# A change to a kernel

A Trainium2 kernel in raw Bass. Each change is traced through the code before it is run; then its result is given, and at the end why.

## The inputs

From the reference program:

~~~python
D_MODEL = 1024
BATCH = 1
SEQ = 1024
DEPTH = 1
DEC_BATCH = 8
DEC_SEQ = 16
PAST_LEN = 512
CHUNK = 64
N_MEM = 256
FOX_HEAD_DIM = 64
FOX_HEADS = D_MODEL // 128
FOX_WIDTH = FOX_HEADS * FOX_HEAD_DIM
POOL_WINDOWS = (2, 4, 8, 16)
POOL_GROUPS = 4
POOL_WIDTH = D_MODEL // 2
POOL_GROUP_DIM = POOL_WIDTH // POOL_GROUPS
POOL_HIST = 15
MEM_HEADS = 4
MEM_WIDTH = D_MODEL // 2
MEM_HEAD_DIM = MEM_WIDTH // MEM_HEADS
N_BRANCH = 3
D_FF = 4 * D_MODEL
Q_BLOCK = 128
EPS = 1e-6
FORGET_BIAS = 2.0
SPLIT_SIZES = (FOX_WIDTH, FOX_WIDTH, FOX_WIDTH, FOX_HEADS, POOL_WIDTH, MEM_WIDTH, N_BRANCH * D_MODEL)
IN_DIM = 3 * FOX_WIDTH + FOX_HEADS + POOL_WIDTH + MEM_WIDTH + N_BRANCH * D_MODEL
kernel_name = 'fox_pool_memory_hybrid_stream_step'
_drawn_inputs = setup_inputs
def setup_inputs(seed: int = 0) -> dict:
    key = jax.random.key(seed)
    ks = jax.random.split(key, 24)
    def nrm(k, shape, scale=1.0):
        return scale * jax.random.normal(k, shape, jnp.float32)
    D = D_MODEL
    return {
        'x_prompt': nrm(ks[0], (BATCH, SEQ, D)),
        'x_sample': nrm(ks[1], (DEC_BATCH, DEC_SEQ, D)),
        'mem_prompt': nrm(ks[2], (BATCH, N_MEM, D)),
        'cache_fox_k': nrm(ks[3], (DEPTH, DEC_BATCH, PAST_LEN, FOX_HEADS, FOX_HEAD_DIM)),
        'cache_fox_v': nrm(ks[4], (DEPTH, DEC_BATCH, PAST_LEN, FOX_HEADS, FOX_HEAD_DIM)),
        'cache_fox_logf': jax.nn.log_sigmoid(FORGET_BIAS + nrm(ks[5], (DEPTH, DEC_BATCH, PAST_LEN, FOX_HEADS), 0.5)),
        'cache_pool': nrm(ks[6], (DEPTH, DEC_BATCH, POOL_HIST, POOL_WIDTH)),
        'cache_mem_k': nrm(ks[7], (DEPTH, DEC_BATCH, N_MEM, MEM_HEADS, MEM_HEAD_DIM)),
        'cache_mem_v': nrm(ks[8], (DEPTH, DEC_BATCH, N_MEM, MEM_HEADS, MEM_HEAD_DIM)),
        'g_attn': 1.0 + nrm(ks[9], (DEPTH, D), 0.1),
        'w_in': nrm(ks[10], (DEPTH, D, IN_DIM), D ** -0.5),
        'b_f': FORGET_BIAS + nrm(ks[11], (DEPTH, FOX_HEADS), 0.1),
        'w_pool': nrm(ks[12], (DEPTH, POOL_GROUPS, POOL_GROUP_DIM, POOL_GROUP_DIM), POOL_GROUP_DIM ** -0.5),
        's_pool': 1.0 + nrm(ks[13], (DEPTH, POOL_WIDTH), 0.1),
        'g_mem': 1.0 + nrm(ks[14], (DEPTH, D), 0.1),
        'w_mkv': nrm(ks[15], (DEPTH, D, 2 * MEM_WIDTH), D ** -0.5),
        'w_br_fox': nrm(ks[16], (DEPTH, FOX_WIDTH, D), FOX_WIDTH ** -0.5),
        'w_br_pool': nrm(ks[17], (DEPTH, POOL_WIDTH, D), POOL_WIDTH ** -0.5),
        'w_br_mem': nrm(ks[18], (DEPTH, MEM_WIDTH, D), MEM_WIDTH ** -0.5),
        'w_out': nrm(ks[19], (DEPTH, D, D), D ** -0.5),
        'g_mlp': 1.0 + nrm(ks[20], (DEPTH, D), 0.1),
        'w_up': nrm(ks[21], (DEPTH, D, D_FF), D ** -0.5),
        'w_down': nrm(ks[22], (DEPTH, D_FF, D), D_FF ** -0.5),
        'g_final': 1.0 + nrm(ks[23], (D,), 0.1),
    }
def setup_inputs(seed=0):
    import zlib
    import numpy as np
    out = dict(_drawn_inputs(seed))
    spreads = {}
    factors = {}
    for name, (base, spread) in spreads.items():
        noise = np.random.default_rng([zlib.crc32(name.encode()), seed]).standard_normal(out[name].shape)
        drawn = base * np.exp(spread * noise) if base else spread * noise
        out[name] = __import__('jax').numpy.asarray(drawn.astype(out[name].dtype))
    for name, factor in factors.items():
        out[name] = (out[name] * factor).astype(out[name].dtype)
    return out
~~~

## The kernel

This version passes the check below. Parts that the changes do not touch are left out, as marked.

~~~python
from contextlib import ExitStack
from dataclasses import dataclass
import concourse.bass as bass
from concourse import mybir
ALU = mybir.AluOpType
ACT = mybir.ActivationFunctionType
F32 = mybir.dt.float32
F32R = mybir.dt.float32r
AX_X = mybir.AxisListType.X
P = 128
BIG = 2.0 ** 127
EPS = 1e-6
COMBOS = ((0, 0), (0, 1), (1, 0))
@dataclass
class Step:
# ... lines 16 to 20 left out
    blocks: int
    e: int
    halves: int
def encoder_program(nc, x_prompt, x_sample, mem_prompt, cache_fox_k, cache_fox_v, cache_fox_logf, cache_pool,
# ... lines 25 to 29 left out
    SEQ = x_prompt.shape[1]
    NB, NQ = x_sample.shape[0], x_sample.shape[1]
    PAST = cache_fox_k.shape[2]
    FH, FD = cache_fox_k.shape[3], cache_fox_k.shape[4]
# ... lines 34 to 39 left out
    KT = D // P
    BT = FW // P
    QT = SEQ // P
# ... lines 43 to 80 left out
    def add(kind, i, j=0, src=None, kt=KT, blocks=3, halves=None, hi=0, c=-1):
        last = plan[-1] if plan else None
        b = last.b + last.blocks if last else 0
# ... lines 84 to 87 left out
        plan.append(Step(kind, i, j, c, b, blocks, e, halves or (2 * blocks if kt == KT else blocks)))
        splits.append(hi)
    splits = []
    weights += [(win[:, :, C_F:C_F + P], KT), (win[:, :, C_U:C_U + P], KT)]
    for j in range(3):
        add("forget", 0, j, blocks=1, halves=2, c=0)
        add("u", 0, j, blocks=1, halves=2, c=1)
    FIRST = len(plan)
    for g, ns in enumerate(((0, 1, 2), (3, 4, 5), (6, 7))):
        for n in ns:
            add("memkv", n, src=wmkv[:, :, (n % 2) * MH * MD + (n // 2) * P:(n % 2) * MH * MD + (n // 2 + 1) * P],
                blocks=1, halves=1)
            if n:
                add("memturn", n - 1, blocks=1, halves=1)
        add("u", g + 1, src=win[:, :, C_U + (g + 1) * P:C_U + (g + 2) * P])
    add("memturn", 2 * MH - 1, blocks=1, halves=1)
# ... lines 104 to 109 left out
    for p in range(BT):
        add("q", p, src=win[:, :, p * P:(p + 1) * P], hi=3)
        add("k", p, src=win[:, :, FW + p * P:FW + (p + 1) * P], hi=3)
        add("v", p, src=win[:, :, 2 * FW + p * P:2 * FW + (p + 1) * P])
        add("kturn", p, halves=3)
        add("vturn", p, halves=3, hi=3)
# ... lines 116 to 126 left out
    for it in range(NCH + 1):
# ... lines 128 to 130 left out
        if it == NCH:
            for j in range(3):
                for n in range(KT):
                    add("last", j, n, blocks=1, halves=1)
# ... lines 135 to 138 left out
    over = {s.c: s.b + s.blocks for s in plan if s.c >= 0}
# ... lines 140 to 142 left out
    for n, what in enumerate(("neg", "plus", "logf", "scan", "turn", "tok", "cs")):
# ... lines 144 to 178 left out
    with ExitStack() as ctx:
        def sem(name):
            return ctx.enter_context(nc.semaphore(name))
        ps = ctx.enter_context(nc.psum_tensor("ps", [P, 8, 512], F32))
# ... lines 183 to 185 left out
        def tensor(name, shape, at, dt=F32):
            size = 4
            for n in shape[1:]:
                size *= n
            assert at % 32 == 0 and at + size <= SIZE, (name, at, size)
            return nc.alloc_sbuf_tensor_at(name, shape, dt, offset=BASE + at)
# ... lines 192 to 195 left out
            return [tensor(f"{name}_hi", shape, at, F32R), tensor(f"{name}_lo", shape, at + size, F32R)]
        A_AT, X_AT, W_AT = 0, 8 * KT * T, 8 * KT * T + 8 * BT * T
        C_AT = W_AT + 6 * 4 * KT * P
        A = parts("act", [P, KT, T], A_AT)
        X = parts("branch", [P, BT, T], X_AT)
        x_raw = tensor("branch_raw", [P, BT, T], X_AT + 4 * BT * T)
        w_raw = [tensor(f"w_raw{k}", [P, KT, P], W_AT + 4096 * k) for k in range(2)]
        W = [parts(f"w{k}", [P, KT, P], W_AT + 8192 + 8192 * k) for k in range(2)]
        ident = tensor("ident", [P, P], C_AT)
        ident_r = tensor("ident_r", [P, P], C_AT + 512, F32R)
        causal_r = tensor("causal_r", [P, P], C_AT + 1024, F32R)
        mask_new = tensor("mask_new", [P, NQ], C_AT + 1600)
        eps_t = tensor("eps_t", [P, 1], C_AT + 1664)
        s_col = tensor("s_col", [P, BT], C_AT + 1696)
        g_col = tensor("g_col", [P, KT], C_AT + 1728)
        cnt_col = tensor("cnt_col", [P, 16], C_AT + 1760)
        small = tensor("small", [P, 20], C_AT + 1824)
        MX, NM, SUM, RC = [[small[:, 4 * i + k:4 * i + k + 1] for k in range(4)] for i in range(4)]
        PAD = small[:, 16:17]
        R_AT = C_AT + 2176
        R2_AT = R_AT + 44544
# ... lines 217 to 222 left out
        ME = [tensor(f"memn_{x}", [P, KT, NMEM], X_AT + 4 * T * (2 + BT * n), F32R) for n, x in enumerate(("hi", "lo"))]
# ... lines 224 to 231 left out
        f_cm = tensor("f_cm", [P, P], R2_AT + 28576)
# ... lines 233 to 242 left out
        fp = [tensor(f"fox_p{k}", [P, SEQ], R_AT + (4096 * k if k < 2 else 77312)) for k in range(3)]
        fpt = parts("fox_pt", [P, QT, 2 * P], R_AT + 8192)
        negc = tensor("fox_negc", [P, 2, SEQ], R_AT + 24576)
        fo = tensor("fox_o", [P, SEQ], R_AT + 32768)
# ... lines 247 to 249 left out
        fk = tensor("fox_k", [P, 2, SEQ], R2_AT + 16384, F32R)
# ... lines 251 to 253 left out
        fot = tensor("fox_ot", [P, 2 * P], R3_AT + 13824)
# ... lines 255 to 257 left out
        QS = parts("qs", [P, BT, P], R3_AT + 5120)
        KS = parts("ks", [P, BT, P], R3_AT + 9216)
# ... lines 260 to 303 left out
        def group(tag, *names):
            return {n: sem(f"{tag}_{n}") for n in names}
        consts_made, consts_step, consts_in = sem("consts_made"), sem("consts_step"), sem("consts_in")
        raw_full = [sem(f"raw_full{k}") for k in range(2)]
        w_hi = [sem(f"w_hi{k}") for k in range(2)]
        w_lo = [sem(f"w_lo{k}") for k in range(2)]
        blk_over = sem("blk_over")
        bank_free = [sem(f"bank_free{k}") for k in range(3)]
        ev_hi = sem("ev_hi")
        g_in = group("g", "attn", "mem", "fin")
        xi = [sem(f"x_in_full{k}") for k in range(4)]
        xn = group("xn", "squared", "rooted", "recip", "scaled", "turned", "hi", "done")
        fs = group("forget", "clear", "log", "turned", "tok", "cache_in", "new_in",
                   "cache_turned", "ext", "c", "cs", "c_stored", "stored", "b_in", "zero", "masks", "mask_sum")
        po = group("pool", "hist_in", "w_in", "w_hi", "w_lo", "hist_t", "clear", "hist", "u", "tail_t", "tail", "step",
                   "first", "pooled", "d_hi", "d_lo", "stored", "mix", "mix_hi", "mix_lo")
        LOG = {n: i + 1 for i, n in enumerate(("sum", "neg", "exp", "plus", "ln", "logf", "neg_logf"))}
        tok_full = sem("tok_full")
        tok_stored = [sem(f"tok_stored{k}") for k in range(NTOK)]
        kst_stored = sem("kst_stored")
        at_s = group("at", "s_over", "s_read", "negmax", "exp", "recip", "p_ready", "t_over", "pt_hi", "pt_lo",
                     "pv_over", "o_low", "o_done", "negc_in", "o_stored")
        sa = group("sample", "k_in", "v_in", "vn_in", "bias_in", "q_clear", "q_pad", "kt_over", "kt_hi", "kt_lo",
                   "s_over", "masked", "s_read", "negmax", "exp", "recip", "p_ready", "pt_over", "pt_hi", "pt_lo",
                   "v_hi", "v_lo", "pv_over", "om", "ot_over", "o_hi", "o_done", "ones", "max", "k_new")
        mg = group("merge", "added", "hi", "lo")
        prod_stored = [sem(f"prod_stored{k}") for k in range(2)]
        prev_in = [sem(f"prev_in{k}") for k in range(3)]
        me = group("mem", "in", "hi", "lo", "q_in0", "q_in1", "q_hi", "q_lo")
        xr = group("refill", "in", "hi", "lo")
        ou = group("out", "xtok_in0", "xtok_in1", "turned", "x", "hg_hi", "hg_lo", "sq", "acc", "summed",
                   "rooted", "rstd")
# ... lines 336 to 342 stand in the diff
        def emptied(eng, b):
            eng.wait_ge(bank_free[b % 3], b // 3 + 1)
        def finished(eng, b):
            eng.wait_ge(blk_over, b + 1)
        def cols(j):
            return slice(j * TB, (j + 1) * TB)
        def tok_use(kind, i, j):
            return {"memturn": i, "kturn": 2 * MH + 6 * i + j, "vturn": 2 * MH + 6 * i + 3 + j,
# ... lines 351 to 389 left out
            nc.vector.tensor_tensor(W[0][0][:, :, F_LO:F_LO + FH], w_raw[0][:, :, 0:FH],
                                    W[0][0][:, :, 0:FH].bitcast(F32), ALU.subtract).then_inc(w_lo[0], 1)
        def split_lo(dve, c):
            if c >= len(weights):
                return
            kt = weights[c][1]
            dve.wait_ge(w_hi[c % 2], c // 2 + 1)
            nc.vector.tensor_tensor(W[c % 2][1][:, 0:kt, :], w_raw[c % 2][:, 0:kt, :],
                                    W[c % 2][0][:, 0:kt, :].bitcast(F32), ALU.subtract).then_inc(w_lo[c % 2], 1)
        UNITS, PAIRS = 16 * BT, 8 * BT
        M_UNITS, M_PAIRS = MH * QT, MH * QT // 2
        def col(group_of, u):
            return group_of[u % 4]
        def turned_rows():
            return ps[:, 2, :].rearrange("p (j w) -> p j w", w=P)
        def own_block(h):
            r = slice(FD * h, FD * (h + 1))
            return r, turned_rows()[r, :, h * NQ:(h + 1) * NQ]
        def turned_tiles():
            return ps[:, 2:4, :].rearrange("p a (x q) -> p (a x) q", q=P)
        def pooled_view(u):
            return u[:, 16 + SEQ:UW].rearrange("p (b t) -> p b t", b=NB)
        def mix_bank(n):
            return ps[:, (0, 1, 4)[n % 3], 0:TB]
        def norm_tile(t):
            if t < NT:
                return A, slice(t * P, (t + 1) * P), g_x, (xp_rows[:, t, :] if t < QT else xs_rows)
            return ME, slice((t - NT) * P, (t - NT + 1) * P), g_m, mem_rows[:, t - NT, :]
# ... lines 418 to 422 left out
        def last_piece(q):
            return slice(q * D // 4, (q + 1) * D // 4)
# ... lines 425 to 442 left out
        def _(sp):
# ... lines 444 to 473 left out
            def forget(what):
# ... lines 475 to 487 left out
                if what == "cs":
                    sp.wait_ge(fs["cs"], 1)
                    sp.dma_start(negc_s.rearrange("(r q) c -> r q c", q=NQ),
                                 f_cs[:].unsqueeze(1).broadcast_to([NB * FH, NQ, PAST + NQ])).then_inc(fs["c_stored"], 16)
            def load_negc(p):
# ... lines 493 to 498 left out
                sp.dma_start(negc[:].rearrange("p h s -> p (h s)"),
                             negc_p[p].partition_broadcast(P)).then_inc(at_s["negc_in"], 16)
# ... lines 501 to 514 left out
            def fox(p, s):
                if s == 17 and p == BT - 1:
                    sp.wait_ge(at_s["t_over"], UNITS)
                    load_keys(samples[0], 0)
                if s == 18:
                    sp.wait_ge(at_s["o_done"], 8 * (p + 1))
                    sp.dma_start(o_fox[:, p, :], fo[:]).then_inc(at_s["o_stored"], 16)
                    if p == BT - 1:
                        sp.wait_ge(at_s["pv_over"], PAIRS)
# ... lines 524 to 527 left out
            def sample(k, s):
                a = samples[k]
                i, part = divmod(s, 3)
# ... lines 531 to 546 left out
            def mem_parts():
                sp.wait_ge(sa["pv_over"], NB)
                sp.wait_ge(sa["v_lo"], NB)
                sp.dma_start(mqs_raw[:], mem_q[:, :, SEQ:T]).then_inc(me["in"], 16)
            def mem(s):
# ... lines 552 to 555 left out
                if s % QT == 2 and s > QT:
                    h = s // QT - 1
                    sp.wait_ge(at_s["o_done"], PAIRS + QT // 2 * (h + 1))
                    sp.dma_start(o_mem[:, h, :], mo[h % 2][:]).then_inc(at_s["o_stored"], 16)
                if s == 18:
                    sp.wait_ge(me["lo"], 3)
                    load_keys(samples[1], 0)
                    load_values(samples[1], 0)
            def refill(k):
                last = at["br", BRANCH.index(1) if k == 0 else 1, KT - 1]
                finished(sp, last.b + 2)
                sp.wait_ge(at_s["o_stored"], 16 * (BT + k * MH))
# ... lines 568 to 587 left out
            def load_xtok(n):
# ... lines 589 to 592 left out
                cs = slice(n * P, (n + 1) * P)
                sp.dma_start(xtok[n % 2][:, 0:QT, :], xp_rows[:, :, cs]).then_inc(ou[f"xtok_in{n % 2}"], 16)
                sp.dma_start(xtok[n % 2][:, QT, :], xs_rows[:, cs]).then_inc(ou[f"xtok_in{n % 2}"], 16)
# ... lines 596 to 603 left out
            for s in plan[FIRST:]:
                for x in range(s.halves):
# ... lines 606 to 628 left out
                    if s.kind in ("memturn", "kturn", "vturn") or s.kind == "qm" and x % 2:
# ... lines 630 to 633 left out
                        cs = slice(s.i * P, (s.i + 1) * P)
                        if s.kind == "memturn":
                            cs = slice(s.i // 2 * P, (s.i // 2 + 1) * P)
                            sp.dma_start((mv_out if s.i % 2 else mk_out)[:, :, cs], buf[:, 0:MT, :]).then_inc(stored, 16)
                        elif s.kind == "qm":
                            sp.dma_start(mem_q[:, s.i, cols(j)], buf[:].rearrange("p t c -> p (t c)")).then_inc(stored, 16)
                        else:
                            big, rest = (kp_out, ks_out) if s.kind == "kturn" else (vp_out, vs_out)
                            tiles = min(3, QT - 3 * j)
                            sp.dma_start(big[:, 3 * j:3 * j + tiles, cs], buf[:, 0:tiles, :]).then_inc(stored, 16)
                            if j == 2:
                                sp.dma_start(rest[:, cs], buf[:, 2, :]).then_inc(stored, 16)
# ... lines 646 to 664 left out
            for t in range(NT):
                sp.wait_ge(fin["y"], t + 1)
                dst = yp_rows[:, t, :] if t < QT else y_sample.rearrange("b q d -> (b q) d")
                sp.dma_start(dst, y_t[t % 3][:]).then_inc(y_stored[t % 3], 16)
# ... lines 669 to 675 left out
        def _(pool):
# ... lines 677 to 683 left out
            nc.gpsimd.affine_select(out=ident[:], in_=ident[:], compare_op=ALU.not_equal, fill=1.0, base=0,
                                    pattern=[[-1, P]], channel_multiplier=1).then_inc(consts_made, 1)
# ... lines 686 to 689 left out
            then_next(nc.gpsimd.memset(f_cm[:], 0.0))
            nc.gpsimd.affine_select(out=f_cm[:], in_=f_cm[:], compare_op=ALU.is_ge, fill=-BIG, base=0,
# ... lines 692 to 698 left out
            pool.wait_ge(at_s["o_stored"], 16 * BT)
# ... lines 700 to 709 left out
        def _(pe):
# ... lines 711 to 727 left out
            pe.wait_ge(consts_made, 1)
# ... lines 729 to 763 left out
            def mix(n):
                g, j = divmod(n, 3)
# ... lines 766 to 769 left out
                    pe.wait_ge(po["d_lo"], g + 1)
                if n >= 3:
                    pe.wait_ge(po["mix_lo"], n - 2)
                for i, (a, z) in enumerate(COMBOS):
                    last = nc.tensor.matmul(mix_bank(n), wp[a][:, g, :], X[z][:, g, cols(j)], start=(i == 0), stop=(i == 2))
                last.then_inc(po["mix"], 1)
            def fox(p, s):
                n = 16 * p
                def scores(u):
                    if n + u == 0:
                        pe.wait_ge(po["mix_lo"], 3 * BT)
                    h, i = divmod(u, QT)
                    if n + u:
                        pe.wait_ge(at_s["s_read"], n + u)
                    keys = (i + 1) * P
                    for lo in range(0, keys, 512):
                        hi = min(lo + 512, keys)
                        for a in range(2):
                            last = nc.tensor.matmul(ps[:, lo // 512, 0:hi - lo], fq[a][:, h, i * P:(i + 1) * P],
                                                    fk[:, h, lo:hi], start=(a == 0), stop=(a == 1 and hi < keys))
                        if hi == keys:
                            last = nc.tensor.matmul(ps[:, lo // 512, hi - lo - P:hi - lo], ident_r[:], causal_r[:],
                                                    start=False, stop=True)
                    last.then_inc(at_s["s_over"], 1)
                def values(u):
                    h, j = u // QT, (n + u) // 2
                    pe.wait_ge(at_s["pt_lo"], n + u + 1)
                    if j:
                        pe.wait_ge(at_s["o_done"], j)
                    blocks = u % QT + 1
                    for x in range(blocks):
                        lo = P if x == blocks - 1 else 0
                        for z in range(2):
                            last = nc.tensor.matmul(ps[:, 4, lo:2 * P], fv[:, x, 2 * h:2 * h + 2, :],
                                                    fpt[z][:, x, lo:2 * P], start=(x == 0 and z == 0),
                                                    stop=(x == blocks - 1 and z == 1))
                    last.then_inc(at_s["pv_over"], 1)
                def turn(u):
                    pe.wait_ge(at_s["p_ready"], n + u + 1)
                    if n + u:
                        pe.wait_ge(at_s["pt_lo"], n + u)
                    for x in range(u % QT + 1):
                        last = nc.tensor.transpose(turned_tiles()[:, x, :], fp[(n + u) % 3][:, x * P:(x + 1) * P], ident[:])
                    last.then_inc(at_s["t_over"], 1)
                if s < 16:
                    scores(s)
                if s >= 4 and s % 2 == 0:
                    if s == 4:
                        emptied(pe, at["vturn", p, 0].b + 2)
                    values(s - 3)
                if 2 <= s <= 17:
                    turn(s - 2)
            def turn_keys(a, i, part):
                c = a.base + i
                if part == 0:
                    pe.wait_ge(sa["k_in"], 16 * (c + 1))
                    if i == 0 and a.new:
                        pe.wait_ge(at_s["s_read"], UNITS)
                    elif i == 0:
                        pe.wait_ge(at_s["exp"], UNITS + M_UNITS)
# ... lines 830 to 836 left out
            def sample(k, s):
                a, (i, part) = samples[k], divmod(s, 3)
                c, b = a.base + i, a.b
                def scores():
# ... lines 841 to 850 left out
                    if i >= 2:
                        pe.wait_ge(sa["o_done"], c - 1)
                    elif i:
                        pass
                    elif a.new:
                        pe.wait_ge(at_s["pt_lo"], UNITS)
                    else:
                        pe.wait_ge(at_s["pt_lo"], UNITS + M_UNITS)
# ... lines 859 to 867 left out
                def values():
# ... lines 869 to 878 left out
                    last.then_inc(sa["pv_over"], 1)
                def turned_out():
# ... lines 881 to 883 left out
                    for j in range(4):
                        lo = j * (P - NQ * a.heads // 4)
                        last = nc.tensor.transpose(ps[:, 2, lo:lo + P], b["om"][:, j * P:(j + 1) * P], ident[:])
                    last.then_inc(sa["ot_over"], 1)
                def turn():
# ... lines 889 to 891 left out
                    elif a.new:
                        pe.wait_ge(at_s["o_done"], PAIRS)
                    else:
                        pe.wait_ge(at_s["o_done"], PAIRS + M_PAIRS)
# ... lines 896 to 915 left out
            def mem(s):
                def scores(u):
                    h, i = divmod(u, QT)
                    if i == 0:
                        pe.wait_ge(me["q_lo"], h + 1)
                    if u == 0:
                        pe.wait_ge(me["lo"], 3)
                    if u >= 2:
                        pe.wait_ge(at_s["exp"], UNITS + u - 1)
# ... lines 925 to 928 left out
                def values(u):
                    h, j = u // QT, u // 2
                    pe.wait_ge(at_s["pt_lo"], UNITS + u + 1)
                    if j:
                        pe.wait_ge(at_s["o_done"], PAIRS + j)
# ... lines 934 to 940 left out
                    last.then_inc(at_s["pv_over"], 1)
                def turn(u):
                    pe.wait_ge(at_s["p_ready"], UNITS + u + 1)
                    pe.wait_ge(at_s["pt_lo"], UNITS + u)
# ... lines 945 to 998 left out
            def last_product(s):
                if s.i == 0 and s.j % 2 == 0:
                    pe.wait_ge(lw["lo"], s.j // 2 + 1)
                if s.j == 0:
                    pe.wait_ge(ff["lo"], 3 * CH * (NCH - 1) + 3 * (CH - 1) + s.i + 1)
# ... lines 1004 to 1010 left out
            def product(s, x, moving, kt=KT, width=TB):
                per = s.halves // s.blocks
                j, part = divmod(x, per)
# ... lines 1014 to 1025 left out
            def turned(s, x):
                b = s.b + x
                emptied(pe, b - 3)
                dst = bank(b)
                if s.kind == "memturn":
                    emptied(pe, at["memkv", s.i, 0].b)
                    for t in range(MT):
                        last = nc.tensor.transpose(dst[:, t * P:(t + 1) * P], kst[s.i % 2][:, t * P:(t + 1) * P], ident[:])
                elif s.kind == "vturn":
                    emptied(pe, at["v", s.i, 0].b + x)
                    for t in range(3):
                        last = nc.tensor.transpose(dst[:, t * P:(t + 1) * P], vf[:, (3 * x + t) * P:(3 * x + t + 1) * P],
                                                   ident[:])
                else:
                    emptied(pe, at["k", s.i, 0].b + x)
                    for t in range(3):
                        last = nc.tensor.transpose(dst[:, t * P:(t + 1) * P], kf[:, (3 * x + t) * P:(3 * x + t + 1) * P],
                                                   ident[:])
                last.then_inc(blk_over, 1)
            for s in plan[FIRST:]:
                for x in range(s.halves):
                    for what in beside.get((s.kind, s.i, s.j, x), ()):
                        beside_pe(*what)
                    j = x * s.blocks // s.halves
# ... lines 1050 to 1053 left out
                    elif s.kind == "br":
                        if s.j == 0 and s.i == 0:
                            pe.wait_ge(po["mix_lo"], 3 * BT)
                        elif s.j == 0:
                            pe.wait_ge(xr["lo"], BT if s.i == 1 else 2 * BT + 1)
                            if s.i == 1:
                                pe.wait_ge(sa["o_done"], NB)
                        product(s, x, X, kt=BT)
                    elif s.kind == "out":
                        if s.i == 0:
                            pe.wait_ge(mg["lo"], 3 * (KT - 1) + j + 1)
# ... lines 1065 to 1071 left out
                    elif s.kind == "down":
                        if s.j == 0:
                            pe.wait_ge(ff["lo"], 3 * CH * s.i + 3 * (CH - 1) + j + 1)
# ... lines 1075 to 1080 left out
        def _(act):
# ... lines 1082 to 1087 left out
            def turned_hi(t):
                act.wait_ge(xn["turned"], t + 1)
                dst, tokens, _, _ = norm_tile(t)
                nc.scalar.activation(dst[0][:, :, tokens], norm_banks(t), ACT.Copy).then_inc(xn["hi"], 1)
# ... lines 1092 to 1113 left out
            act.wait_ge(consts_made, 1)
# ... lines 1115 to 1142 left out
            def mix(n):
                g, j = divmod(n, 3)
# ... lines 1145 to 1149 left out
            def exponent(u, src, dst, scale):
                if u < UNITS:
                    act.wait_ge(at_s["s_read"], u + 1)
                else:
                    act.wait_ge(at_s["negmax"], u - UNITS + 1)
                    if u - UNITS >= 3:
                        act.wait_ge(at_s["t_over"], u - 2)
                bias = col(MX if u < UNITS else NM, u)
                nc.scalar.activation(dst, src, ACT.Exp, bias=bias, scale=scale,
                                     accum_out=col(SUM, u)).then_inc(at_s["exp"], 1)
            def turned_parts(u, dst, blocks):
                act.wait_ge(at_s["t_over"], u + 1)
                if u % 2 == 0 and u:
                    act.wait_ge(at_s["pv_over"], u // 2)
                nc.scalar.activation(dst[0][:, 0:blocks, u % 2 * P:(u % 2 + 1) * P], turned_tiles()[:, 0:blocks, :],
                                     ACT.Copy).then_inc(at_s["pt_hi"], 1)
            def normalise(u, p):
                act.wait_ge(at_s["recip"], u + 1)
                nc.scalar.activation(p, p, ACT.Copy, scale=col(RC, u)).then_inc(at_s["p_ready"], 1)
            def fox(p, s):
                u = 16 * p + s
                def p_of(x):
                    return fp[x % 3][:, 0:(x % QT + 1) * P]
                if 1 <= s <= 16:
                    normalise(u - 1, p_of(u - 1))
                if s < 16 and s % 2 == 0:
                    exponent(u, p_of(u), p_of(u), -1.0)
                if s >= 4 and s % 2 == 0:
                    h = (s - 3) // QT
                    r, other = slice(FD * h, FD * (h + 1)), slice(FD * (1 - h), FD * (2 - h))
                    act.wait_ge(at_s["pv_over"], (u - 3) // 2 + 1)
                    nc.scalar.activation(fot[r, :], ps[other, 4, 0:2 * P], ACT.Copy).then_inc(at_s["o_low"], 1)
                if 2 <= s <= 17:
                    turned_parts(u - 2, fpt, (u - 2) % QT + 1)
                if s < 16 and s % 2:
                    exponent(u, p_of(u), p_of(u), -1.0)
            def mem_parts():
                act.wait_ge(sa["ot_over"], NB)
                act.wait_ge(sa["v_lo"], NB)
                act.wait_ge(me["in"], 48)
                nc.scalar.activation(mk[0][:], mk_raw[:], ACT.Copy).then_inc(me["hi"], 1)
                queries_hi(0)
                nc.scalar.activation(mv[0][:], mv_raw[:], ACT.Copy).then_inc(me["hi"], 1)
                nc.scalar.activation(MQS[0][:], mqs_raw[:], ACT.Copy).then_inc(me["hi"], 1)
            def queries_hi(h):
                act.wait_ge(me[f"q_in{h % 2}"], 16 * (h // 2 + 1))
                if h >= 2:
                    act.wait_ge(at_s["s_over"], UNITS + QT * (h - 1))
                nc.scalar.activation(mq[h % 2][0][:], mq_raw[h % 2][:], ACT.Copy).then_inc(me["q_hi"], 1)
            def mem(s):
                u = UNITS + s
# ... lines 1201 to 1204 left out
                if 2 <= s <= M_UNITS + 1:
                    turned_parts(u - 2, mpt, MT)
# ... lines 1207 to 1210 left out
            def keys_hi(a, i, part):
                c = a.base + i
                if i == 0 and part == 0:
                    act.wait_ge(at_s["pv_over"], PAIRS if a.new else PAIRS + M_PAIRS)
# ... lines 1215 to 1220 left out
            def sample(k, s):
                a, (i, part) = samples[k], divmod(s, 3)
                c, b = a.base + i, a.b
                p = b["p"][:, 0:a.width()]
                def out():
# ... lines 1226 to 1231 left out
                    else:
                        nc.scalar.activation(b["os"][:, :, (i - 1) * NQ:i * NQ], turned_rows()[:, :, 0:NQ],
                                             ACT.Copy).then_inc(sa["o_done"], 1)
# ... lines 1235 to 1249 left out
                elif part == 1:
# ... lines 1251 to 1261 left out
                    if i:
                        act.wait_ge(sa["pv_over"], c)
# ... lines 1264 to 1270 left out
            def refill(k, g):
                if g == 0:
                    act.wait_ge(xr["in"], 16 * BT * (k + 1))
                nc.scalar.activation(X[0][:, g, 0:SEQ], x_raw[:, g, 0:SEQ], ACT.Copy).then_inc(xr["hi"], 1)
                if k and g == BT - 1:
                    act.wait_ge(sa["o_done"], 2 * NB)
                    nc.scalar.activation(X[0][:, :, SEQ:T], sm["os"][:], ACT.Copy).then_inc(xr["hi"], 1)
# ... lines 1278 to 1282 left out
            def last_hi(q):
                act.wait_ge(lw["in"], 16)
                nc.scalar.activation(LW[0][:, :, last_piece(q)], last_raw[:, :, last_piece(q)], ACT.Copy).then_inc(lw["hi"], 1)
# ... lines 1286 to 1317 left out
            def leave(s, j):
# ... lines 1319 to 1333 left out
                if s.kind == "up":
                    i = 3 * (CH * s.i + s.j) + j
                    emptied(act, b)
                    nc.scalar.activation(AC[s.i % 2][0][:, s.j, cols(j)], ff_r[i % 2][:], ACT.Square).then_inc(ff["hi"], 1)
                    return
                if s.kind == "br":
                    if s.i == 2:
                        i = 3 * s.j + j
                        act.wait_ge(mg["added"], 3 * KT + i + 1)
                        nc.scalar.activation(M[0][:, s.j, cols(j)], prod1[i % 2][:], ACT.Copy, scale=0.5).then_inc(mg["hi"], 1)
# ... lines 1344 to 1362 left out
                elif s.kind == "qm":
                    n = tok_use(s.kind, s.i, j)
                    tok_free(act, s.kind, s.i, j, n)
                    if s.i == 0 and j == 0:
                        act.wait_ge(at_s["t_over"], UNITS)
# ... lines 1368 to 1376 left out
                elif s.kind in ("q", "k"):
                    dst, rest, scale = (fq, QS, FD ** -0.5) if s.kind == "q" else (fk, KS, 1.0)
# ... lines 1379 to 1381 left out
                    for h in range(2):
                        r = slice(FD * h, FD * (h + 1))
                        for y in ((r, slice(FD * (1 - h), FD * (2 - h))) if s.kind == "q" else (r,)):
                            last = nc.scalar.activation((dst[0] if s.kind == "q" else dst)[y, h, j * TB:j * TB + width],
# ... lines 1386 to 1414 left out
            for s in plan[FIRST:]:
                per = s.halves // s.blocks
# ... lines 1417 to 1433 left out
        def _(dve):
            dve.wait_ge(consts_made, 1)
            nc.vector.tensor_copy(ident_r[:], ident[:])
# ... lines 1437 to 1449 left out
            def turned_lo(t):
                dst, tokens, _, _ = norm_tile(t)
                dve.wait_ge(xn["hi"], t + 1)
                nc.vector.tensor_tensor(dst[1][:, :, tokens], norm_banks(t), dst[0][:, :, tokens].bitcast(F32),
# ... lines 1454 to 1460 left out
                if t == 4:
                    forget_lo(dve)
                if t == 5:
                    split_lo(dve, 1)
            for k in range(1, 3):
                last = nc.vector.memset(u_t[k][:], 0.0)
            last.then_inc(po["clear"], 1)
            split_lo(dve, 2)
            nc.vector.memset(f_zero[:], 0.0).then_inc(fs["zero"], 1)
            dve.wait_ge(fs["masks"], 1)
            nc.vector.tensor_copy(causal_r[:], f_cm[:])
            nc.vector.tensor_reduce(mask_new[:], f_m4[:].rearrange("p h q -> p q h"), AX_X,
                                    ALU.add).then_inc(fs["mask_sum"], 1)
            dve.wait_ge(fs["mask_sum"], 1)
            nc.vector.tensor_scalar(mask_new[:], mask_new[:], -1.0, BIG, ALU.add, ALU.mult)
            def forget(what):
                if what == "neg":
                    emptied(dve, plan[4].b)
                    nc.vector.tensor_tensor(f_x[:], f_x[:], f_e[:], ALU.add).then_inc(fs["log"], 1)
                    dve.wait_ge(fs["log"], LOG["sum"])
                    nc.vector.scalar_tensor_tensor(out=f_e[:], in0=f_x[:], scalar=-1.0, in1=f_x[:], op0=ALU.mult,
# ... lines 1482 to 1502 left out
                if what == "cs":
                    dve.wait_ge(fs["ext"], 1)
                    dve.wait_ge(fs["new_in"], 16 * NB)
                    nc.vector.tensor_tensor_scan(f_cs[:], f_ext[:], f_zero[:, 0:PAST + NQ], 0.0, ALU.add,
                                                 ALU.add).then_inc(fs["cs"], 1)
            steps = [0]
            def pool_means(g):
# ... lines 1510 to 1521 left out
                for x in range(g + 1):
                    dst, d = u_t[1 + x % 2], 2 ** x
                    nc.vector.tensor_tensor(dst[:, d:UW], src[:, d:UW], src[:, 0:UW - d], ALU.add).then_inc(po["step"], 1)
                    steps[0] += 1
                    dve.wait_ge(po["step"], steps[0])
                    src = dst
# ... lines 1528 to 1544 left out
                                        ALU.subtract).then_inc(po["d_lo"], 1)
            def mix(n):
                g, j = divmod(n, 3)
                dve.wait_ge(po["mix_hi"], n + 1)
                nc.vector.scalar_tensor_tensor(out=X[1][:, g, cols(j)], in0=mix_bank(n), scalar=s_col[:, g:g + 1],
                                               in1=X[0][:, g, cols(j)].bitcast(F32), op0=ALU.mult,
                                               op1=ALU.subtract).then_inc(po["mix_lo"], 1)
            def reciprocal(u):
                dve.wait_ge(at_s["exp"], u + 1)
                nc.vector.reciprocal(col(RC, u), col(SUM, u)).then_inc(at_s["recip"], 1)
            def turned_parts(u, dst, blocks):
                cs = slice(u % 2 * P, (u % 2 + 1) * P)
                dve.wait_ge(at_s["pt_hi"], u + 1)
                nc.vector.tensor_tensor(dst[1][:, 0:blocks, cs], turned_tiles()[:, 0:blocks, :],
                                        dst[0][:, 0:blocks, cs].bitcast(F32), ALU.subtract).then_inc(at_s["pt_lo"], 1)
            def fox(p, s):
                u, i = 16 * p + s, s % QT
                n = (i + 1) * P
                if 1 <= s <= 16:
                    reciprocal(u - 1)
                if s < 16:
                    if s == 0:
                        dve.wait_ge(at_s["negc_in"], 16 * (p + 1))
                    dve.wait_ge(at_s["s_over"], u + 1)
                    if u >= 3:
                        dve.wait_ge(at_s["t_over"], u - 2)
                    nc.vector.memset(PAD, 0.0)
                    nc.vector.tensor_tensor_reduce(out=fp[u % 3][:, 0:n],
                                                   in0=ps[:, 0:2, :].rearrange("p a c -> p (a c)")[:, 0:n],
                                                   in1=negc[:, s // QT, 0:n], scale=-1.0, scalar=3.0e38, op0=ALU.add,
                                                   op1=ALU.min, accum_out=col(MX, u)).then_inc(at_s["s_read"], 1)
                if 2 <= s <= 17:
                    turned_parts(u - 2, fpt, (u - 2) % QT + 1)
                if s >= 4 and s % 2 == 0:
                    h, i = divmod(s - 3, QT)
                    j = (u - 3) // 2
                    dve.wait_ge(at_s["o_low"], j + 1)
                    if s == 4 and p:
                        dve.wait_ge(at_s["o_stored"], 16 * p)
                    r = slice(FD * h, FD * (h + 1))
                    nc.vector.tensor_tensor(fo[r, (i - 1) * P:(i + 1) * P], ps[r, 4, 0:2 * P], fot[r, :],
                                            ALU.add).then_inc(at_s["o_done"], 1)
            def mem_parts():
                for n, (dst, src) in enumerate(((mk, mk_raw), (mv, mv_raw), (MQS, mqs_raw))):
                    dve.wait_ge(me["hi"], n + 1)
                    nc.vector.tensor_tensor(dst[1][:], src[:], dst[0][:].bitcast(F32), ALU.subtract).then_inc(me["lo"], 1)
                    if n == 0:
                        queries_lo(0)
            def queries_lo(h):
                dve.wait_ge(me["q_hi"], h + 1)
                nc.vector.tensor_tensor(mq[h % 2][1][:], mq_raw[h % 2][:], mq[h % 2][0][:].bitcast(F32),
                                        ALU.subtract).then_inc(me["q_lo"], 1)
            def mem(s):
                u = UNITS + s
# ... lines 1599 to 1605 left out
                if 2 <= s <= M_UNITS + 1:
                    turned_parts(u - 2, mpt, MT)
                if s >= 4 and s % 2 == 0:
                    h, i = divmod(s - 3, QT)
                    j = (s - 3) // 2
                    dve.wait_ge(at_s["pv_over"], PAIRS + j + 1)
                    if h >= 2 and i == 1:
                        dve.wait_ge(at_s["o_stored"], 16 * (BT + h - 1))
                    nc.vector.tensor_copy(mo[h % 2][:, (i - 1) * P:(i + 1) * P],
                                          ps[:, 4, 0:2 * P]).then_inc(at_s["o_done"], 1)
# ... lines 1616 to 1624 left out
            def queries(a, i):
# ... lines 1626 to 1628 left out
                for x in range(2):
                    w = P + NQ * per
                    for h in range(per):
                        r = slice(P // per * h, P // per * (h + 1))
                        dst = a.b["qpad"][x][r, :].rearrange("p (j w) -> p j w", w=w)[:, :, h * NQ:(h + 1) * NQ]
                        last = nc.vector.tensor_copy(dst, a.q[x][r, :, i * NQ:(i + 1) * NQ].bitcast(F32))
                last.then_inc(sa["q_pad"], 1)
            def first(k, part):
                a = samples[k]
                if part == 0:
                    dve.wait_ge(at_s["pv_over"], PAIRS + M_PAIRS * k)
# ... lines 1640 to 1652 left out
            def sample(k, s):
                a, (i, part) = samples[k], divmod(s, 3)
                c, b = a.base + i, a.b
                def masked_out():
                    dve.wait_ge(sa["pv_over"], c)
# ... lines 1658 to 1660 left out
                def out():
                    if a.new:
                        dve.wait_ge(sa["o_hi"], c)
                        cs = slice(SEQ + (i - 1) * NQ, SEQ + i * NQ)
                        for h in range(2):
                            r, src = own_block(h)
                            last = nc.vector.tensor_tensor(X[1][r, :, cs], src, X[0][r, :, cs].bitcast(F32), ALU.subtract)
                        last.then_inc(sa["o_done"], 1)
# ... lines 1669 to 1717 left out
            def refill(k, g):
                n = k * BT + g + 1
                dve.wait_ge(xr["hi"], n)
                nc.vector.tensor_tensor(X[1][:, g, 0:SEQ], x_raw[:, g, 0:SEQ], X[0][:, g, 0:SEQ].bitcast(F32),
                                        ALU.subtract).then_inc(xr["lo"], 1)
                if k and g == BT - 1:
                    dve.wait_ge(xr["hi"], n + 1)
                    nc.vector.tensor_tensor(X[1][:, :, SEQ:T], sm["os"][:], X[0][:, :, SEQ:T].bitcast(F32),
                                            ALU.subtract).then_inc(xr["lo"], 1)
# ... lines 1727 to 1730 left out
            def last_lo(q):
                dve.wait_ge(lw["hi"], q + 1)
                nc.vector.tensor_tensor(LW[1][:, :, last_piece(q)], last_raw[:, :, last_piece(q)],
                                        LW[0][:, :, last_piece(q)].bitcast(F32), ALU.subtract).then_inc(lw["lo"], 1)
# ... lines 1735 to 1770 left out
            def leave(s, j):
# ... lines 1772 to 1774 left out
                if s.kind in ("q", "k"):
                    dst, rest, scale = (fq, QS, FD ** -0.5) if s.kind == "q" else (fk, KS, 1.0)
                    dve.wait_ge(ev_hi, s.e + j + 1)
                    high, low = dst if s.kind == "q" else (dst, dst)
                    if s.kind == "k":
                        nc.vector.tensor_copy(kf[:, cols(j)], src)
                    for h in range(2):
                        r, other = slice(FD * h, FD * (h + 1)), slice(FD * (1 - h), FD * (2 - h))
# ... lines 1783 to 1808 left out
                elif s.kind == "br":
# ... lines 1810 to 1817 left out
                    gate, dst = (gate1, prod1[i % 2]) if s.i else (gate0, prod0[i % 2])
                    gate = gate2 if s.i == 2 and s.j == 1 else gate
                    finished(dve, b)
                    nc.vector.scalar_tensor_tensor(out=dst[:], in0=gate[:, cols(j)], scalar=1.0, in1=src, op0=ALU.add,
# ... lines 1822 to 1826 left out
                    nc.vector.tensor_tensor(dst[:], dst[:], prev[i % 3][:], ALU.add).then_inc(mg["added"], 1)
                    if s.i == 2:
                        dve.wait_ge(mg["hi"], i + 1)
                        nc.vector.scalar_tensor_tensor(out=M[1][:, s.j, cols(j)], in0=dst[:], scalar=0.5,
                                                       in1=M[0][:, s.j, cols(j)].bitcast(F32), op0=ALU.mult,
                                                       op1=ALU.subtract).then_inc(mg["lo"], 1)
# ... lines 1833 to 1846 left out
                elif s.kind == "up":
# ... lines 1848 to 1856 left out
                    dve.wait_ge(ff["hi"], i + 1)
                    nc.vector.tensor_tensor(AC[s.i % 2][1][:, s.j, cols(j)], ff_a[i % 2][:],
                                            AC[s.i % 2][0][:, s.j, cols(j)].bitcast(F32), ALU.subtract).then_inc(ff["lo"], 1)
# ... lines 1860 to 1863 left out
            for s in plan[FIRST:]:
                per = s.halves // s.blocks
# ... lines 1866 to 1895 left out
~~~

## The check

Each version is built for the chip and then run in the instruction-level simulator with its race detector on. The run must end, and the outputs must be finite and agree with the reference within bounds. A version can fail by a data race, a semaphore race, a deadlock, NaN or inf, wrong values, a read of memory that it has not written, or a refusal by the build. The simulator fills memory that was never written with NaN and refuses most reads of bytes that still belong to an earlier tile.

## Change 1, to the kernel above

~~~diff
--- before.py
+++ after.py
@@ -203,7 +203,7 @@
         W = [parts(f"w{k}", [P, KT, P], W_AT + 8192 + 8192 * k) for k in range(2)]
         ident = tensor("ident", [P, P], C_AT)
         ident_r = tensor("ident_r", [P, P], C_AT + 512, F32R)
-        causal_r = tensor("causal_r", [P, P], C_AT + 1024, F32R)
+        causal = tensor("causal", [P, P], C_AT + 1024)
         mask_new = tensor("mask_new", [P, NQ], C_AT + 1600)
         eps_t = tensor("eps_t", [P, 1], C_AT + 1664)
         s_col = tensor("s_col", [P, BT], C_AT + 1696)
@@ -322,7 +322,7 @@
         tok_stored = [sem(f"tok_stored{k}") for k in range(NTOK)]
         kst_stored = sem("kst_stored")
         at_s = group("at", "s_over", "s_read", "negmax", "exp", "recip", "p_ready", "t_over", "pt_hi", "pt_lo",
-                     "pv_over", "o_low", "o_done", "negc_in", "o_stored")
+                     "pv_over", "o_low", "o_done", "negc_in", "future", "o_stored")
         sa = group("sample", "k_in", "v_in", "vn_in", "bias_in", "q_clear", "q_pad", "kt_over", "kt_hi", "kt_lo",
                    "s_over", "masked", "s_read", "negmax", "exp", "recip", "p_ready", "pt_over", "pt_hi", "pt_lo",
                    "v_hi", "v_lo", "pv_over", "om", "ot_over", "o_hi", "o_done", "ones", "max", "k_new")
@@ -336,7 +336,6 @@
         ff = group("ffn", "a", "hi", "lo")
         fin = group("fin", "turned", "y")
         y_stored = [sem(f"y_stored{k}") for k in range(3)]
-        spare = [sem(f"spare{k}") for k in range(1)]
         lw = group("w_last", "in", "hi", "lo")
         def bank(b):
             return ps[:, 5 + b % 3, :]
@@ -398,8 +397,13 @@
                                     W[c % 2][0][:, 0:kt, :].bitcast(F32), ALU.subtract).then_inc(w_lo[c % 2], 1)
         UNITS, PAIRS = 16 * BT, 8 * BT
         M_UNITS, M_PAIRS = MH * QT, MH * QT // 2
+        def first_query(u):
+            return (QT - 1 - u % QT) * P
         def col(group_of, u):
             return group_of[u % 4]
+        def place(u):
+            c = 1 - u % 2 if u < UNITS else u % 2
+            return slice(c * P, (c + 1) * P)
         def turned_rows():
             return ps[:, 2, :].rearrange("p (j w) -> p j w", w=P)
         def own_block(h):
@@ -778,7 +782,7 @@
                 def scores(u):
                     if n + u == 0:
                         pe.wait_ge(po["mix_lo"], 3 * BT)
-                    h, i = divmod(u, QT)
+                    h, i = u // QT, QT - 1 - u % QT
                     if n + u:
                         pe.wait_ge(at_s["s_read"], n + u)
                     keys = (i + 1) * P
@@ -786,17 +790,14 @@
                         hi = min(lo + 512, keys)
                         for a in range(2):
                             last = nc.tensor.matmul(ps[:, lo // 512, 0:hi - lo], fq[a][:, h, i * P:(i + 1) * P],
-                                                    fk[:, h, lo:hi], start=(a == 0), stop=(a == 1 and hi < keys))
-                        if hi == keys:
-                            last = nc.tensor.matmul(ps[:, lo // 512, hi - lo - P:hi - lo], ident_r[:], causal_r[:],
-                                                    start=False, stop=True)
+                                                    fk[:, h, lo:hi], start=(a == 0), stop=(a == 1))
                     last.then_inc(at_s["s_over"], 1)
                 def values(u):
                     h, j = u // QT, (n + u) // 2
                     pe.wait_ge(at_s["pt_lo"], n + u + 1)
                     if j:
                         pe.wait_ge(at_s["o_done"], j)
-                    blocks = u % QT + 1
+                    blocks = QT - (u - 1) % QT
                     for x in range(blocks):
                         lo = P if x == blocks - 1 else 0
                         for z in range(2):
@@ -808,7 +809,7 @@
                     pe.wait_ge(at_s["p_ready"], n + u + 1)
                     if n + u:
                         pe.wait_ge(at_s["pt_lo"], n + u)
-                    for x in range(u % QT + 1):
+                    for x in range(QT - u % QT):
                         last = nc.tensor.transpose(turned_tiles()[:, x, :], fp[(n + u) % 3][:, x * P:(x + 1) * P], ident[:])
                     last.then_inc(at_s["t_over"], 1)
                 if s < 16:
@@ -1161,7 +1162,7 @@
                 act.wait_ge(at_s["t_over"], u + 1)
                 if u % 2 == 0 and u:
                     act.wait_ge(at_s["pv_over"], u // 2)
-                nc.scalar.activation(dst[0][:, 0:blocks, u % 2 * P:(u % 2 + 1) * P], turned_tiles()[:, 0:blocks, :],
+                nc.scalar.activation(dst[0][:, 0:blocks, place(u)], turned_tiles()[:, 0:blocks, :],
                                      ACT.Copy).then_inc(at_s["pt_hi"], 1)
             def normalise(u, p):
                 act.wait_ge(at_s["recip"], u + 1)
@@ -1169,7 +1170,7 @@
             def fox(p, s):
                 u = 16 * p + s
                 def p_of(x):
-                    return fp[x % 3][:, 0:(x % QT + 1) * P]
+                    return fp[x % 3][:, 0:first_query(x) + P]
                 if 1 <= s <= 16:
                     normalise(u - 1, p_of(u - 1))
                 if s < 16 and s % 2 == 0:
@@ -1180,7 +1181,7 @@
                     act.wait_ge(at_s["pv_over"], (u - 3) // 2 + 1)
                     nc.scalar.activation(fot[r, :], ps[other, 4, 0:2 * P], ACT.Copy).then_inc(at_s["o_low"], 1)
                 if 2 <= s <= 17:
-                    turned_parts(u - 2, fpt, (u - 2) % QT + 1)
+                    turned_parts(u - 2, fpt, QT - (u - 2) % QT)
                 if s < 16 and s % 2:
                     exponent(u, p_of(u), p_of(u), -1.0)
             def mem_parts():
@@ -1468,7 +1469,7 @@
             split_lo(dve, 2)
             nc.vector.memset(f_zero[:], 0.0).then_inc(fs["zero"], 1)
             dve.wait_ge(fs["masks"], 1)
-            nc.vector.tensor_copy(causal_r[:], f_cm[:])
+            nc.vector.tensor_copy(causal[:], f_cm[:]).then_inc(consts_made, 1)
             nc.vector.tensor_reduce(mask_new[:], f_m4[:].rearrange("p h q -> p q h"), AX_X,
                                     ALU.add).then_inc(fs["mask_sum"], 1)
             dve.wait_ge(fs["mask_sum"], 1)
@@ -1553,18 +1554,19 @@
                 dve.wait_ge(at_s["exp"], u + 1)
                 nc.vector.reciprocal(col(RC, u), col(SUM, u)).then_inc(at_s["recip"], 1)
             def turned_parts(u, dst, blocks):
-                cs = slice(u % 2 * P, (u % 2 + 1) * P)
+                cs = place(u)
                 dve.wait_ge(at_s["pt_hi"], u + 1)
                 nc.vector.tensor_tensor(dst[1][:, 0:blocks, cs], turned_tiles()[:, 0:blocks, :],
                                         dst[0][:, 0:blocks, cs].bitcast(F32), ALU.subtract).then_inc(at_s["pt_lo"], 1)
             def fox(p, s):
-                u, i = 16 * p + s, s % QT
-                n = (i + 1) * P
+                u = 16 * p + s
+                n = first_query(u) + P
                 if 1 <= s <= 16:
                     reciprocal(u - 1)
                 if s < 16:
                     if s == 0:
                         dve.wait_ge(at_s["negc_in"], 16 * (p + 1))
+                    dve.wait_ge(at_s["future"], u + 1)
                     dve.wait_ge(at_s["s_over"], u + 1)
                     if u >= 3:
                         dve.wait_ge(at_s["t_over"], u - 2)
@@ -1574,15 +1576,15 @@
                                                    in1=negc[:, s // QT, 0:n], scale=-1.0, scalar=3.0e38, op0=ALU.add,
                                                    op1=ALU.min, accum_out=col(MX, u)).then_inc(at_s["s_read"], 1)
                 if 2 <= s <= 17:
-                    turned_parts(u - 2, fpt, (u - 2) % QT + 1)
+                    turned_parts(u - 2, fpt, QT - (u - 2) % QT)
                 if s >= 4 and s % 2 == 0:
-                    h, i = divmod(s - 3, QT)
+                    h, i = (s - 3) // QT, QT - 1 - (s - 3) % QT
                     j = (u - 3) // 2
                     dve.wait_ge(at_s["o_low"], j + 1)
                     if s == 4 and p:
                         dve.wait_ge(at_s["o_stored"], 16 * p)
                     r = slice(FD * h, FD * (h + 1))
-                    nc.vector.tensor_tensor(fo[r, (i - 1) * P:(i + 1) * P], ps[r, 4, 0:2 * P], fot[r, :],
+                    nc.vector.tensor_tensor(fo[r, i * P:(i + 2) * P], ps[r, 4, 0:2 * P], fot[r, :],
                                             ALU.add).then_inc(at_s["o_done"], 1)
             def mem_parts():
                 for n, (dst, src) in enumerate(((mk, mk_raw), (mv, mv_raw), (MQS, mqs_raw))):
~~~

### Trace

1. Hunks in order.
 - `causal_r` (F32R) becomes `causal` (F32), at the same offset C_AT + 1024, with the same 512 bytes per partition.
 - Group `at_s` gains `"future"`.
 - The list `spare`, holding one semaphore, goes.
 - New helpers: `first_query(u)` = (7 - u % 8) * 128, and `place(u)`, the column half of `fpt` (swapped for u < UNITS).
 - PE `scores`: i is reversed. The mask matmul `ident_r` x `causal_r` into banks 0 and 1 goes, and `stop=(a == 1)` is set everywhere.
 - PE `values` and `turn`: block counts are reversed.
 - ACT `turned_parts`, `p_of` and the call in `fox`: reversed widths and `place(u)`.
 - DVE setup: the copy writes `causal` and increments `consts_made`.
 - DVE `turned_parts` and `fox`: `place(u)`, reversed n, a new wait on `at_s["future"]`, and fo columns `i * P:(i + 2) * P`.

2. Space and counts. QT = SEQ // P = 8, BT = 512 // 128 = 4, UNITS = 64. The causal tile occupies 1024 to 1536 past C_AT, and `mask_new` starts at 1600, so nothing moves. One semaphore leaves and one enters, so the total is unchanged. Are `causal_r` or `spare` still named in a left-out line? The printed lines that used `causal_r` are all changed by the diff. The left-out lines cannot be read and are not guessed at.

3. The DVE setup copy. `nc.vector.tensor_copy(causal[:], f_cm[:])` is F32 to F32 in SBUF, legal on VectorE, and comes after `dve.wait_ge(fs["masks"], 1)`. Its increment goes to `consts_made`, on which PE, ACT and DVE wait for 1. Can this increment satisfy those waits in place of Pool's? DVE's own first instruction is `dve.wait_ge(consts_made, 1)`, so the count is already 1, from Pool's `affine_select` on `ident`, before DVE reaches the copy. The printed waits for 1 are therefore met by Pool's increment alone. No printed line waits for 2, and no printed line reads `causal`.

4. Reversed tile widths. At u=0, i=7 and keys=1024: lo=0 fills bank 0 and lo=512 fills bank 1, 512 fp32 each, one bank per matmul. DVE's n = first_query(0) + P = 896 + 128 = 1024, which agrees. At u=5, i=2, keys=384, n=256+128=384. At u=7, i=0, keys=128, n=128. At u=8, h=1 and i=7 again. ACT's `p_of(7)` spans 0:128, and PE `turn(7)` runs QT - 7 = 1 block. `turned_parts` takes 8 - 7 = 1 block on both ACT and DVE. The widths agree on all engines.

5. Pairs. `values(s - 3)` is called at s=4 with u=1: blocks = 8 - 0 = 8. The pair is u=0 (i=7, 8 blocks) and u=1 (i=6, 7 blocks). `place(0)` is 128:256 and `place(1)` is 0:128, so columns 0:128 hold tile 6 and 128:256 hold tile 7. For x=7, lo=P, so only tile 7's half is read, and that half has 8 blocks. For u=7: blocks = 8 - 6 = 2, with tile 1 at 128:256 and tile 0 at 0:128; x=1 reads the upper half only. The `fo` write at s=4 has i = 7 - 1 = 6 and columns 768:1024. At s=10, u=7, i=0 and columns are 0:256. At s=18, s-3=15, so h=1 and i=0. The output addresses are right. For `mem`, u >= 64 keeps `u % 2`, and its copy into `mo` keeps its own indices.

6. Earlier reach of the first unit. `scores(0)` now reads `fq` columns 896:1024 and `fk` columns 0:1024, where it formerly read 128 of each. Are all three k blocks written by then? PE's `kturn` at x=0 runs `emptied(pe, b - 3)`, and b - 3 is the first v block. ACT and DVE handle k before v in plan order, so a later slot is covered. The line that places `fox` s=0 is left out, so this can be neither closed nor turned into a fault. It stays merely possible.

7. The mask. Who now adds -BIG above the diagonal? The accumulating matmul that did it is deleted. DVE's `tensor_tensor_reduce` adds only `negc[:, s // QT, 0:n]`, and `load_negc` broadcasts one row to all partitions, which cannot be triangular. No added line adds `causal` to the scores. If the program ran on, future keys inside each diagonal block would get weight, and the values would be wrong.

8. The new wait. DVE at s=0, p=0 executes `dve.wait_ge(at_s["negc_in"], 16)`, then `dve.wait_ge(at_s["future"], u + 1)`, that is `future >= 1`. Which instruction increments `future`? The diff's added lines hold increments of `s_over`, `pt_hi`, `pt_lo`, `o_done`, `s_read` and `consts_made`, none of `future`. Could an unchanged left-out line do it? Before the change `at_s` had no key `"future"`, so any executed line naming it would have failed in the version that passes. Pool and SP have no changed lines at all. The semaphore therefore stays at 0.

9. Following it. DVE's queue stops at u=0 before the `tensor_tensor_reduce`, so `s_read` stays 0. PE issues `scores(0)` and increments `s_over`, then at u=1 blocks on `pe.wait_ge(at_s["s_read"], 1)`, if a bank wait has not stopped it first. ACT's `exponent(0)` blocks on `act.wait_ge(at_s["s_read"], 1)`. SP's later stores of `fo` need `o_done` at 8 or more and never go out. The hang guide of the Trainium skill names an unsatisfiable semaphore wait as a usual cause of a kernel-level hang. This one holds on every schedule.

10. Weighing. The unmet `future` wait is certain and is reached at the first attention unit. The missing mask would give wrong finite values, but lies behind it, since `s_read` never rises. The wider first read in step 6 is only possible. The extra increment of `consts_made` is ordered behind Pool's. The forecast is a deadlock with DVE waiting on `at_s["future"]` for 1.

Verdict before the run: it deadlocks (chance of passing: 2 in 100).

### Result

The version deadlocked.

~~~text
DeadlockException: Deadlock detected!
simulate(): machine quiescent with 42 timeline(s) still parked — deadlock:
  core 0 I-1203: parked on SemWait { wait: SyncWait { sync_type: semaphore, id: 217, ant_name: Some("prod_stored0"), wait_mode: sem_ge_imm, wait_value: Some(192), wait_reg: None }, receive_overhead_ns: 8 }
  core 0 I-14820: parked on SemWait { wait: SyncWait { sync_type: semaphore, id: 171, ant_name: Some("at_s_read"), wait_mode: sem_ge_imm, wait_value: Some(1), wait_reg: None }, receive_overhead_ns: 8 }
  core 0 I-17540: parked on SemWait { wait: SyncWait { sync_type: semaphore, id: 183, ant_name: Some("at_future"), wait_mode: sem_ge_imm, wait_value: Some(1), wait_reg: None }, receive_overhead_ns: 11 }
  core 0 I-2304: parked on SemWait { wait: SyncWait { sync_type: semaphore, id: 171, ant_name: Some("at_s_read"), wait_mode: sem_ge_imm, wait_value: Some(1), wait_reg: None }, receive_overhead_ns: 29 }
[cut]
~~~

## Trying a fix

Steps 8 and 9 found it: I-17540 waits for `at_future` at 1, and I-14820 and I-2304 wait for `at_s_read` at 1. The repair must also supply step 7's mask: Pool adds `causal` to `negc`'s diagonal block, once per unit, and increments `future`.

~~~diff
--- before.py
+++ after.py
@@ -701,4 +701,12 @@
             for k in range(2):
                 pool.wait_ge(prod_stored[k], 16 * 3 * KT // 2)
+            pool.wait_ge(consts_made, 2)
+            for u in range(UNITS):
+                if u % 16 == 0:
+                    pool.wait_ge(at_s["negc_in"], 16 * (u // 16 + 1))
+                if u:
+                    pool.wait_ge(at_s["s_read"], u)
+                block = negc[:, u % 16 // QT, first_query(u):first_query(u) + P]
+                nc.gpsimd.tensor_tensor(block, block, causal[:], ALU.add).then_inc(at_s["future"], 1)
             pool.wait_ge(at_s["o_stored"], 16 * BT)
             for i in range(NB):
~~~

Each of the 64 units gets one increment of `future`. Descending tiles never read a masked block again, and the wait on `s_read` keeps Pool's write behind VectorE's last read of it. No space or semaphore is added. The risks are left-out lines: another increment of `consts_made`, Pool work before the loop that waits too late, or the wider first read of step 6. Banks emptied in order make the last unlikely, so a pass is likely. Chance of passing: 85 in 100.

The patched version deadlocked.

~~~text
DeadlockException: Deadlock detected!
simulate(): machine quiescent with 42 timeline(s) still parked — deadlock:
  core 0 I-1203: parked on SemWait { wait: SyncWait { sync_type: semaphore, id: 217, ant_name: Some("prod_stored0"), wait_mode: sem_ge_imm, wait_value: Some(192), wait_reg: None }, receive_overhead_ns: 8 }
  core 0 I-14952: parked on DeviceAcquire { device: Engine { engine: Activation, component: WAIT_STAGE }, role: OTHER, parts: DeviceParts { mask: 65535, mode: 0 } }
  core 0 I-14952: parked on SemWait { wait: SyncWait { sync_type: semaphore, id: 171, ant_name: Some("at_s_read"), wait_mode: sem_ge_imm, wait_value: Some(1), wait_reg: None }, receive_overhead_ns: 8 }
  core 0 I-14954: parked on DeviceAcquire { device: Engine { engine: Activation, component: WAIT_STAGE }, role: OTHER, parts: DeviceParts { mask: 65535, mode: 0 } }
[cut]
~~~

### A second try, on top of the first

The run shows that the cause held and the patch fell short. `s_read` still stays below 1. The printed waits are cut before VectorE's own. I-14952 is I-14820 moved by the loop's 132 instructions: 64 adds, 63 waits on `s_read`, 4 on `negc_in` and one on `consts_made`. I-1203 did not move, so it was issued before the loop. It waits for `prod_stored0` at 192, which is 12 stores of 16. It is likely a left-out Pool wait ahead of `pool.wait_ge(at_s["o_stored"], 16 * BT)`: Pool then never reaches the loop, `future` stays 0, VectorE stops, and those products are never stored. The add has to come from a queue that is at the unit already. No printed Pool line after the masks offers an earlier place, so VectorE makes the add itself.

~~~diff
--- before.py
+++ after.py
@@ -701,12 +701,4 @@
             for k in range(2):
                 pool.wait_ge(prod_stored[k], 16 * 3 * KT // 2)
-            pool.wait_ge(consts_made, 2)
-            for u in range(UNITS):
-                if u % 16 == 0:
-                    pool.wait_ge(at_s["negc_in"], 16 * (u // 16 + 1))
-                if u:
-                    pool.wait_ge(at_s["s_read"], u)
-                block = negc[:, u % 16 // QT, first_query(u):first_query(u) + P]
-                nc.gpsimd.tensor_tensor(block, block, causal[:], ALU.add).then_inc(at_s["future"], 1)
             pool.wait_ge(at_s["o_stored"], 16 * BT)
             for i in range(NB):
@@ -1575,4 +1567,10 @@
                     if s == 0:
                         dve.wait_ge(at_s["negc_in"], 16 * (p + 1))
+                    if u:
+                        dve.wait_ge(at_s["s_read"], u)
+                    else:
+                        dve.wait_ge(consts_made, 2)
+                    block = negc[:, s // QT, n - P:n]
+                    nc.vector.tensor_tensor(block, block, causal[:], ALU.add).then_inc(at_s["future"], 1)
                     dve.wait_ge(at_s["future"], u + 1)
                     dve.wait_ge(at_s["s_over"], u + 1)
~~~

`future` now rises in VectorE's own queue just before its wait, so no other engine can hold it back. `negc_in`, `consts_made` and `s_read` come before each add, and the wait on `future` comes before the read. Masked blocks are not read by later, smaller tiles. No space is added. What remains is the wider first read of step 6 or a left-out wait fitted to the old tile order; both look unlikely. Chance of passing: 86 in 100.

The patched version passed the check.

The run confirms that a kept reversed order, with `causal` added to `negc` on VectorE, passes; the patched version was not run on a chip. It cures the hang and supplies the mask. VectorE makes the 64 adds that the first try gave to Pool. Within a head, the new wait on `s_read` puts each add behind the previous tile's read, which covers the block that the add writes. Both stand in VectorE's queue, and no run tested whether the queue's order alone would do.

The second forecast's "no other engine can hold it back" is false: at s = 0 the add stands behind `dve.wait_ge(at_s["negc_in"], 16 * (p + 1))`, which SP's load raises. The first try counted on Pool not waiting too late before the loop, and the second called I-1203 likely a left-out wait. The kernel listing leaves that wait out, but the context lines of both patches print it directly ahead of the loop: `pool.wait_ge(prod_stored[k], 16 * 3 * KT // 2)`, which is 192 with `KT` at 8. So the second try's "No printed Pool line after the masks offers an earlier place" is false too, and so is its claim that the add has to come from a queue already at the unit: Pool's loop could be placed ahead of that wait. No run tried this, and the Pool lines further ahead are not all printed.

## Why change 1 failed

A wait is met only by increments of instructions that can run before the wait is passed. That follows from the code and the messages, and the Trainium skill's hang guide lists unsatisfiable waits among the causes of hangs, so a chip would hang too (not run).

Before the change, VectorE had no wait on `future`. PE did the masking itself, ahead of its increment of `s_over`, so the wait on `s_over` covered the mask as well.

The first try showed the second half of the rule: an increment in the program is not enough if its queue cannot reach it. Pool's loop stood behind the wait for `prod_stored` at 192. The products stored there are written by VectorE in its `br` blocks, and VectorE was stopped at its wait on `future`, which closes a circle. The order of a queue counts as much as the semaphores. VectorE's add stands in the waiting queue, and the waits ahead of it ask for nothing that comes after it.

The trace in hindsight. The forecast was right, and by the real cause. Steps 8 and 9 decided it. One false statement stands in step 8: "the diff's added lines hold increments of `s_over`, `pt_hi`, `pt_lo`, `o_done`, `s_read` and `consts_made`". Of these only the `consts_made` increment is on an added line; the other five are on context lines. The conclusion is unaffected.

Step 7's second fault, the lost mask, was repaired in both tries, so no run shows what happens without it. Step 6 left open whether the wider first read comes too early. The patched version keeps that read and passed, so the doubt is settled for this program in the simulator.

The reversed order fits an add into `negc` in place: smaller tiles do not read the blocks already masked for their head.

To carry over. When a change adds a semaphore and a wait on it, find the instruction that increments it before tracing anything else. Then check that the queue holding that instruction can reach it without anything that stands behind the new wait. When the change also deletes an operation such as the mask matmul, check that its replacement was really added.
